# A change to a kernel

A Trainium2 kernel in raw Bass. Each change is traced through the code before it is run; then its result is given, and at the end why.

## The inputs

From the reference program:

~~~python
D_MODEL = 1024
BATCH = 1
SEQ = 256
DEPTH = 1
CONV_WIDTH = 512
CONV_K = 31
HGRN_HEADS = 4
HGRN_DK = 128
HGRN_DV = 128
HGRN_KW = HGRN_HEADS * HGRN_DK
HGRN_VW = HGRN_HEADS * HGRN_DV
CHUNK = 64
MEM_LEN = 256
XA_HEADS = 4
XA_HEAD_DIM = D_MODEL // XA_HEADS
N_GROUPS = 4
EXPERTS_PER_GROUP = 8
N_EXPERTS = N_GROUPS * EXPERTS_PER_GROUP
TOP_K = 2
D_FF = 512
EPS = 1e-6
ROUTER_BIAS_SCALE = 0.01
_COLS = (CONV_WIDTH, CONV_WIDTH, HGRN_KW, HGRN_KW, HGRN_VW, HGRN_VW, D_MODEL, D_MODEL)
IN_COLS = sum(_COLS)
SPLITS = [sum(_COLS[:i]) for i in range(1, len(_COLS))]
DEPTH_2 = 2
GRID_W = 64
CTX_LEN = 256
HEAD_DIM = 64
NA_HEADS = D_MODEL // 2 // HEAD_DIM
NA_WIN_ROWS = 8
NA_WIN_COLS = 16
DIFF_HEAD_DIM = 64
DIFF_V_DIM = 2 * DIFF_HEAD_DIM
DIFF_HEADS = D_MODEL // 2 // DIFF_V_DIM
NA_WIDTH = NA_HEADS * HEAD_DIM
DIFF_QK_WIDTH = DIFF_HEADS * 2 * DIFF_HEAD_DIM
DIFF_V_WIDTH = DIFF_HEADS * DIFF_V_DIM
ATTN_OUT_WIDTH = NA_WIDTH + DIFF_V_WIDTH
CONV_WIDTH_2 = 3
def setup_inputs(seed=0):
    out = dict(first_inputs(seed))
    for name, value in second_inputs(seed + 1).items():
        if name != "x":
            out[name + "_2"] = value
    return out
def setup_inputs(seed=0):
    import zlib
    import numpy as np
    out = dict(_drawn_inputs(seed))
    spreads = {}
    factors = {'norm_mix_g': 2.85,
     'conv_ln_b': 13.709,
     'hgrn_onorm_g': 5.743,
     'norm_xa_g': 8.0,
     'norm_mem_g': 3.864,
     'router_group_b': 64.0,
     'router_expert_b': 21.376,
     'na_rpb_2': 4.899,
     'conv_b': 8.0,
     'conv_ln_g': 8.0,
     'norm_ffn_g': 8.0}
    for name, (base, spread) in spreads.items():
        noise = np.random.default_rng([zlib.crc32(name.encode()), seed]).standard_normal(out[name].shape)
        drawn = base * np.exp(spread * noise) if base else spread * noise
        out[name] = jnp.asarray(drawn.astype(out[name].dtype))
    for name, factor in factors.items():
        out[name] = (out[name] * factor).astype(out[name].dtype)
    return out
~~~

## The kernel

This version passes the check below. Parts that the changes do not touch are left out, as marked.

~~~python
from contextlib import ExitStack
import concourse.bass as bass
from concourse import mybir
F32 = mybir.dt.float32
U32 = mybir.dt.uint32
I32 = mybir.dt.int32
F32R = mybir.dt.float32r
ALU = mybir.AluOpType
ACT = mybir.ActivationFunctionType
AX = mybir.AxisListType
P = 128
T = 256
TT = T // P
D = 1024
KC = D // P
CW = 512
# ... lines 17 to 21 left out
GROUPS, PER_GROUP = 4, 8
EXPERTS = GROUPS * PER_GROUP
FF = 512
PLACES = 64
PAIRS, QUADS = 8, 4
EX_TURNS = PAIRS + QUADS
ORDERED = 2 * PAIRS
# ... lines 29 to 31 left out
NMOD = 9
NAH, HD = 8, 64
DH = 4
GRID = 64
# ... lines 36 to 40 left out
VECTORS = 2 * NMOD
MOD_IN, MOD_LEVELS = 7, 12
BATCH = 4
TURNS = MOD_LEVELS // BATCH + VECTORS - MOD_LEVELS
# ... lines 45 to 81 left out
R_CONVB, R_LNG, R_LNB, R_LB, R_ONORM, R_SUBLN, R_NG2, R_C, R_CCTX, R_END = 32, 36, 40, 44, 52, 53, 54, 102, 110, 118
# ... lines 83 to 85 left out
SCRATCH = 14336
def program(nc, x_in, mem, norm_mix_g, w_in, conv_w, conv_b, conv_ln_g, conv_ln_b, conv_w_out, hgrn_lb_logits,
# ... lines 88 to 93 left out
    with ctx:
        def sb(name, shape, dt=F32):
            return ctx.enter_context(nc.sbuf_tensor(name, shape, dt))
# ... lines 97 to 122 left out
        ht = sb("ht", [P, KC, KEYS])
        scratch = sb("scratch", [P, SCRATCH])
        ring = sb("ring", [P, RING, UNIT])
        x = sb("x", [P, TT, D])
        side = sb("side", [P, 2, TT * D])
        cx = side[:, 0, :].rearrange("p (t d) -> p t d", t=TT)
# ... lines 129 to 135 stand in the diff
        eps = sb("eps", [P, 1])
        overflow = sb("overflow", [P, 1], I32)
        order = sb("order", [P, EXPERTS], I32)
        ss = sb("ss", [P, TT])
        std = sb("std", [P, TT])
        rstd = sb("rstd", [P, TT])
        router_w = sb("router_w", [P, KC, GROUPS + EXPERTS])
        router_b = sb("router_b", [P, GROUPS + EXPERTS])
        comb = sb("comb", [P, TT, EXPERTS])
        mod = sb("mod", [P, 2, NMOD, 2, KC])
        mod_scale = sb("mod_scale", [P, 8, KC])
        silu_c = sb("silu_c", [P, KC, 32 + 2 * BATCH - 2])
        small = sb("small", [P, 96])
# ... lines 149 to 155 left out
        lo = ctx.enter_context(nc.psum_tensor("lo", [P, 4, 512], F32))
        hi = ctx.enter_context(nc.psum_tensor("hi", [P, 4, 512], F32))
        ident, flip8, rot = mats[:, 0, :], mats[:, 1, :], mats[:, 2, :]
        def part(at, *shape):
            n = 1
            for s in shape:
                n *= s
            v = scratch[:, at:at + n]
            if len(shape) == 1:
                return v
            if len(shape) == 2:
                return v.rearrange("p (a b) -> p a b", a=shape[0])
            return v.rearrange("p (a b c) -> p a b c", a=shape[0], b=shape[1])
# ... lines 169 to 331 left out
        oN = part(4224, CC, T)
        reset = part(0, CC * T)
        merged = side[:, 1, :].rearrange("p (c t) -> p c t", c=KC)
        LEVELS = 7
        xq, xk, xv = part(4096, KC, T), part(6144, KC, T), part(0, TT, D)
        xp, xpt, xo = part(2048, XH, TT, T), part(12 * D, 2, 2, T), part(4096, KC, T)
        sg, ub, sq = part(12288, 2, T), part(12800, 2, T), part(13312, 2, T)
        rstd_x, rstd_c = part(13824, T), part(14080, T)
        first_squares, ADDS = sg[:, 0], KC - 2
        lg = part(4096, TT, GROUPS + EXPERTS)
        hg, onehot, weighted = part(0, KC, 2 * PLACES), part(1024, TT, 2, PLACES), part(1280, TT, 2, PLACES)
# ... lines 343 to 351 stand in the diff
            return m // BATCH if m < MOD_LEVELS else MOD_LEVELS // BATCH + m - MOD_LEVELS
        def first_of(m):
            return m // BATCH * BATCH if m < MOD_LEVELS else m
        mrow = [(part(13440 + P + PLACES, 2 * T), tmp[:])[turn_of(m) % 2 if m < MOD_LEVELS else m % 2] for m in range(VECTORS)]
        mrow[16] = part(12288, 2 * T)
# ... lines 357 to 363 stand in the diff
        qb = kept[:, 2048:3072].rearrange("p (h n) -> p h n", h=CC)
        ap_, apt = part(12288, 4, KEYS), htpart(3072, 2, 4 * P)
        rawq, rtmp = part(12288, CC, T), part(13312, CC, T)
        dO, dsq = (unit_of(U_ATT + 5)[:, 2048 + 1024 * a:3072 + 1024 * a].rearrange("p (h n) -> p h n", h=CC) for a in range(2))
# ... lines 368 to 372 left out
        xw = part(8192, KC, 2 * T)
# ... lines 374 to 381 left out
        cT = side[:, 0, :].rearrange("p (c t) -> p c t", c=KC)
        un = vm = merged
        u0 = ht[:, :, T:2 * T]
# ... lines 385 to 391 left out
        rms_sq, rms_ms, rms_std = (sem("rms_" + n) for n in ("sq", "ms", "std"))
# ... lines 393 to 395 left out
        rt_mm, rt_comb, rt_flag, act_in, act_out = (sem(n) for n in ("rt_mm", "rt_comb", "rt_flag", "act_in", "act_out"))
        ex_onehot, ex_weighted, ex_gathered, ex_hg, ex_sgd, ex_hd, ex_turned, ex_hTd, ex_back_turned, ex_back, ex_yd, ex_done = (
            sem("ex_" + n) for n in ("onehot", "weighted", "gathered", "hg", "sg", "h", "turned", "hT", "back_turned", "back", "y", "done"))
        dn_loaded, dn_gu, dn_sgd, dn_hd, dn_down, dn_added = (sem("dn_" + n) for n in ("loaded", "gu", "sg", "h", "down", "added"))
        moe_done, ex_wcol, ex_ylo = sem("moe_done"), sem("ex_wcol"), sem("ex_ylo")
        ex_order = sem("ex_order")
        wcol = small[:, 84:85]
        md_copied, md_turned, md_cols, md_scales = (sem("md_" + n) for n in ("copied", "turned", "cols", "scales"))
# ... lines 404 to 407 left out
        un_done, xn_hi, xn_lo = sem("un_done"), sem("xn_hi"), sem("xn_lo")
# ... lines 409 to 416 left out
        def expert_of(w, at, order="e (p k) n -> p (e k) n"):
            return w[0, at].rearrange(order, p=P)
        @block.sync
        def _(sp):
# ... lines 421 to 426 left out
            def load(n, halves):
                if n >= RING:
                    sp.wait_ge(unit_used[n % RING], n // RING)
                for dst, src in halves():
                    sp.dma_start(dst, src).then_inc(unit_loaded[n % RING], 16)
# ... lines 432 to 494 left out
            sp.wait_ge(ex_order, 1)
# ... lines 496 to 517 left out
            for j, c in enumerate((2, 4, 0, 3, 5, 1)):
# ... lines 519 to 522 left out
            for t in range(TT):
                sp.wait_ge(out_ready, 2 * t + 2)
                sp.dma_start(out[0, t * P:t * P + P, :], xn[:, t, :]).then_inc(out_stored, 16)
            sp.wait_ge(out_stored, 16 * TT)
# ... lines 527 to 533 stand in the diff
            pool.dma_start(router_b[:, 0:GROUPS], router_group_b[0].partition_broadcast(P)).then_inc(consts_loaded, 16)
            pool.dma_start(router_b[:, GROUPS:], router_expert_b[0].partition_broadcast(P)).then_inc(consts_loaded, 16)
            pool.wait_ge(norm_turned, 4)
            pool.dma_start(masks, k_masks).then_inc(consts_loaded, 16)
# ... lines 538 to 542 left out
            pool.wait_ge(md_scales, 1)
            for dst, src in ((cos, k_rope[:, 0, :]), (sin, k_rope[:, 1, :])):
                pool.dma_start(dst, src).then_inc(rope_loaded, 16)
            pool.wait_ge(ex_turned, EX_TURNS)
            for dst, src in ((window, k_window), (lam_in, diff_lambda_2[0].partition_broadcast(P))):
                pool.dma_start(dst, src).then_inc(rope_loaded, 16)
# ... lines 549 to 561 left out
            for t in range(TT):
                for r in range(2):
                    for a in range(T // GRID):
                        src = bass.AP(rpb_pad.tensor, (7 + a - 2 * t - r) * P, [[1, GRID], [15 * P, NAH], [1, GRID]])
                        pool.dma_start(bias[GRID * r:GRID * r + GRID, t::2, GRID * a:GRID * a + GRID], src).then_inc(bias_loaded, 16)
# ... lines 567 to 571 left out
        def _(act):
            link = Link(act, act_chain)
            def col(r, n=1, t=0):
                return cols[:, t, r:r + n]
            def norm_stats(r, src, turned=0, ready=None, squares=xn, halves=range(TT)):
# ... lines 577 to 580 left out
                for t in halves:
                    if ready:
                        act.wait_ge(ready[0], TT * ready[1] - TT + t + 1)
                    act.activation(squares[:, t, :], src[:, t, :], ACT.Square, accum_out=ss[:, t:t + 1]).then_inc(norm_sq, 1)
# ... lines 585 to 596 left out
            act.dma_start(rows[R_NG2:R_C, 0, :], norm_g_2.rearrange("l j (c p) -> (l j c) p", p=P)).then_inc(rows_loaded, 16)
# ... lines 598 to 601 left out
            def in_round(q):
# ... lines 603 to 607 left out
                act.activation(home, w, ACT.Copy).then_inc(in_hi, 1)
# ... lines 609 to 613 left out
            for c in range(KC):
                act.wait_ge(norm_turned, c // 2 + 1)
                act.activation(x_split[:, 0, c], hi[:, c // 2, (c % 2) * T:(c % 2 + 1) * T], ACT.Identity, scale=col(R_MIX + c)).then_inc(norm_ready, 1)
            in_round(1)
            in_round(2)
            act.activation(silu_c[:, :, 2 * BATCH - 2], col(R_C, KC), ACT.Silu).then_inc(col_math, 1)
            act.activation(silu_c[:, :, 2 * BATCH - 1], col(R_CCTX, KC), ACT.Silu).then_inc(col_math, 1)
            act.activation(lbc[:, 0, :], small[:, 0:CC], ACT.Sigmoid).then_inc(col_math, 1)
            def mod_copied(m):
                wait_used(act, u_mod(m) + 1)
                act.activation(mrow[m], mbank[m], ACT.Copy).then_inc(md_copied, 1)
            def mod_cols(m):
                act.wait_ge(md_turned, turn_of(m) + 1)
                at = 2 * KC * first_of(m)
                act.activation(mod[:].rearrange("p l m v c -> p (l m v c)")[:, at:2 * KC * (m + 1)], tbank[m][:, 0:2 * KC * (m + 1) - at], ACT.Copy).then_inc(md_cols, 1)
            for j in range(10):
                for q in range(4 * j + 3, min(4 * j + 6, IN_PIECES)):
                    in_round(q)
                if j in (1, 2, 3, 5):
                    src, dst, fun, done = {1: (lo[:, 2:4, :], cg_sig, ACT.Sigmoid, mix_cg), 2: (lo[:, 0:2, :], qT, ACT.Silu, mix_q),
# ... lines 634 to 686 left out
            act.activation(eb[0], eb[0], ACT.Exp, scale=-0.5).then_inc(rms_std, 1)
            mx_round(4)
            act.wait_ge(mix_math, 3)
            act.activation(o_hi[:], oN, ACT.Copy).then_inc(mx_xhi, 1)
# ... lines 691 to 693 left out
            for h in range(2):
                act.wait_ge(mix_math, 5 + h)
                act.activation(both_hi[:, 4 * h:4 * h + 4], merged[:, 4 * h:4 * h + 4], ACT.Copy).then_inc(mx_xhi, 1)
# ... lines 697 to 702 left out
            def round_up(n, w, dst, step):
# ... lines 704 to 706 left out
                act.activation(dst, w, ACT.Copy).then_inc(gs_hi, 1)
            def round_down(n, w, b, step):
# ... lines 709 to 711 left out
                act.activation(d_split[:, b, 0], w, ACT.Copy).then_inc(ds_hi, 1)
            def round_x(rows, ready=None):
                for h in range(2):
                    if ready:
                        act.wait_ge(ready, 2 * h + 2)
                    act.activation(x_split[:, 0, 4 * h:4 * h + 4], rows[:, 4 * h:4 * h + 4], ACT.Copy).then_inc(xs_hi, 1)
# ... lines 718 to 735 left out
            act.activation(xq[:, 0:4, :], lo[:, 0:2, :], ACT.Copy).then_inc(xa_q, 1)
# ... lines 737 to 741 left out
            act.activation(xq[:, 4:8, :], lo[:, 2:4, :], ACT.Copy).then_inc(xa_q, 1)
# ... lines 743 to 746 left out
            act.activation(xv[:, :, 0:512], lo[:, 0:2, :], ACT.Copy).then_inc(xa_v, 1)
# ... lines 748 to 755 left out
            for h in range(XH):
                act.wait_ge(sc_t, h + 1)
                act.activation(xpt[:, h % 2], lo[:, h % 2, :], ACT.Copy).then_inc(sc_pt, 1)
# ... lines 759 to 763 left out
            norm_out(3, 0, moe_gain)
            mod_cols(16)
            act.wait_ge(fm_turned, 1)
            act.activation(cT, hi[:, :, :], ACT.Copy).then_inc(fm_copied, 1)
            act.wait_ge(fm_copied, 1)
            act.activation(u0, cT, ACT.Square).then_inc(rms_sq, 1)
            mod_copied(17)
            act.wait_ge(rms_ms, 3)
            act.activation(rstd_c, hi[:, 0, 0:T], ACT.Sqrt, bias=eps[:], scale=P / D).then_inc(rms_std, 1)
            mod_cols(17)
            act.wait_ge(act_in, 1)
# ... lines 775 to 780 stand in the diff
                act.activation(ex_sg, lo[:, 0, :], ACT.Silu).then_inc(ex_sgd, 1)
            def expert_turned(i):
                act.wait_ge(ex_turned, i + 1)
                act.activation(ex_hT, lo[:, 0, :], ACT.Copy).then_inc(ex_hTd, 1)
# ... lines 785 to 787 left out
                act.activation(summed, lo[:, 1, 0:T], ACT.Copy, accum_out=wcol).then_inc(ex_wcol, 1)
            def expert_out(i):
# ... lines 790 to 792 left out
                for h in range(2):
                    act.activation(y_split[:, 0, h * 512:h * 512 + 512], lo[:, 2 + h, :], ACT.Copy, scale=wcol).then_inc(ex_yd, 1)
            def round_piece(q):
# ... lines 796 to 800 left out
                for n, w, k in parts:
                    act.activation(wp[:, q % SLOTS, 0, k:k + w.shape[1], :], w, ACT.Copy).then_inc(piece_hi, 2 // len(parts))
            def early_round(q):
# ... lines 804 to 807 left out
                act.activation(home, w, ACT.Copy).then_inc(piece_hi, 2)
            def early_hidden(tile):
                act.wait_ge(h_mul, tile + 1)
                act.activation(hs[:, tile % 8, 0], ub[:, tile % 2], ACT.Copy).then_inc(h_hi, 1)
# ... lines 812 to 822 left out
            for i in range(PAIRS):
                if i == 2:
                    act.wait_ge(md_scales, 1)
                    for c in range(KC):
                        act.wait_ge(un_done, c + 1)
                        act.activation(xs[:, c, 0], u0[:, c], ACT.Identity, bias=mod[:, 0, 0, 1, c:c + 1], scale=1.0).then_inc(xn_hi, 1)
# ... lines 829 to 833 left out
            with act.If(act.value_load(overflow[0:1, 0:1], min_val=0, max_val=1)):
# ... lines 835 to 838 left out
                act.wait_ge(dn_added, EXPERTS + 1)
                act.wait_ge(dn_down, EXPERTS)
# ... lines 841 to 866 left out
            def norm_hi(use, c, shift, dst, src):
                act.wait_ge(un_done, KC * use + c + 1)
                act.activation(dst, src, ACT.Identity, bias=shift[:, c:c + 1], scale=1.0).then_inc(xn_hi, 1)
            def hidden_hi(f, s):
                act.wait_ge(h_mul, FTILES * f + s + 1)
                act.activation(hs[:, s % 8, 0], ub[:, s % 2], ACT.Copy).then_inc(h_hi, 1)
# ... lines 873 to 883 left out
            def squares(use, d, e):
# ... lines 885 to 890 left out
                src = cT if use == 0 else xT
# ... lines 892 to 1076 left out
        def _(pe):
            def mm(dst, lhsT, rhs, start=True, stop=True, **kw):
                return pe.matmul(dst, lhsT, rhs, start=start, stop=stop, **kw)
# ... lines 1080 to 1302 left out
            pe.wait_ge(md_cols, turn_of(15) + 1)
# ... lines 1304 to 1354 left out
            ins.then_inc(rt_mm, 1)
            mod_turn(16)
            pe.wait_ge(ctx_loaded, 16)
            for t in range(TT):
                for c in range(KC):
                    ins = pe.transpose(hi[:, c // 2, (c % 2) * T + t * P:(c % 2) * T + t * P + P], cx[:, t, c * P:c * P + P], ident)
# ... lines 1361 to 1363 left out
            for c in range(KC):
                ins = mm(hi[:, 0, 0:T], means[:, 1, :], u0[:, c, :], c == 0, c == KC - 1)
            ins.then_inc(rms_ms, 1)
            mod_turn(17)
            keep_busy(hi[:, 1], 4)
            pe.wait_ge(rt_comb, 1)
            ranks, counts = lo[:, 1, 0:TT * EXPERTS].rearrange("p (t n) -> p t n", t=TT), lo[:, 1, TT * EXPERTS:(TT + 1) * EXPERTS]
            mm(ranks[:, 0, :], before_me, chosen[:, 0, :])
# ... lines 1372 to 1381 stand in the diff
                        ins.then_inc(ex_gathered, 1)
            def scatter(i):
                for t in range(TT):
                    for h in range(2):
                        for a in range(2):
                            ins = mm(hi[:, 2 * t + h, :], back_r[:, t * P:t * P + P], y_split[:, a, h * 512:h * 512 + 512], i + a == 0, i == EX_TURNS - 1 and a == 1,
# ... lines 1388 to 1394 stand in the diff
                         tile_position=(0, width * e), skip_group_check=True)
                return ins
            def expert_up(i, bank, half):
                count = experts_in(i)
                for pair in range(count // 2):
                    wait_unit(pe, u_expert(i, bank, half, pair))
                for k in range(4):
                    for e in range(count):
                        n = u_expert(i, bank, half, e // 2)
                        ins = places(i, e, n, bank, hg[:, 4 * half + k, :], expert_cols(n, e % 2)[:, k, :], half + k == 0, half == 1 and k == 3)
# ... lines 1405 to 1426 left out
            def expert_downs(i):
                pe.wait_ge(ex_hTd, i + 1)
                if i + 1 < EX_TURNS:
                    pe.wait_ge(ex_hg, 2 * i + 4)
# ... lines 1431 to 1479 left out
                        ins = mm(hi[:, h, :], back_r[:, t * P:t * P + P], y_split[:, a, h * 512:h * 512 + 512], a == 0, a == 1, skip_group_check=True)
                ins.then_inc(ex_done, 1)
            for i in range(PAIRS):
# ... lines 1483 to 1488 stand in the diff
                expert_up(i, 1, 1)
                if i:
                    pe.wait_ge(ex_ylo, 2 * i)
                    if i == 1:
                        pe.wait_ge(rms_std, 3)
                    scatter(i - 1)
                pe.wait_ge(ex_onehot, i + 2)
                gather()
# ... lines 1497 to 1503 left out
            with pe.If(pe.value_load(overflow[0:1, 0:1], min_val=0, max_val=1)):
                pe.wait_ge(x_ready, 2 * TT + 1)
                pe.wait_ge(ex_hg, 2 * PAIRS + 2)
# ... lines 1507 to 1528 left out
                pe.wait_ge(dn_added, EXPERTS + 1)
            for i in range(PAIRS, EX_TURNS):
# ... lines 1531 to 1538 left out
                pe.wait_ge(ex_hg, 2 * i + 2)
# ... lines 1540 to 1857 left out
        def _(dve):
            link = Link(dve, dve_chain)
            tt, ts, stt = dve.tensor_tensor, dve.tensor_scalar, dve.scalar_tensor_tensor
            def col(r, n=1, t=0):
                return cols[:, t, r:r + n]
# ... lines 1863 to 2101 left out
            for h in range(XH):
# ... lines 2103 to 2105 left out
                ts(nm, mx, -XD ** -0.5, None, ALU.mult).then_inc(sc_nm, 1)
# ... lines 2107 to 2109 left out
            for h in range(XH):
# ... lines 2111 to 2113 left out
                for t in range(TT):
                    ts(xp[:, h, t, :], xp[:, h, t, :], r[:, t:t + 1], None, ALU.mult).then_inc(sc_p, 1)
# ... lines 2116 to 2124 left out
            dve.wait_ge(rt_mm, 1)
# ... lines 2126 to 2140 left out
            tt(shifted, groups, gmax.broadcast_to([P, TT, GROUPS]), ALU.subtract).then_inc(act_in, 1)
# ... lines 2142 to 2151 left out
            tt(small[:, 32:34].unsqueeze(2), m2, m1, ALU.subtract).then_inc(act_in, 1)
            dve.wait_ge(act_out, 1)
            link(dve.tensor_reduce(gsum, gexp, AX.X, ALU.add))
            link(dve.reciprocal(gp, gsum))
            dve.wait_ge(act_out, 2)
# ... lines 2157 to 2165 left out
            for t in range(TT):
                ins = tt(comb4[:, t], ghot[:, t].unsqueeze(2).broadcast_to([P, GROUPS, PER_GROUP]),
                         both[:, t].unsqueeze(1).broadcast_to([P, GROUPS, PER_GROUP]), ALU.mult)
# ... lines 2169 to 2171 left out
            ts(chosen, comb[:, :, :], 0.0, float(CW), ALU.is_gt, ALU.mult).then_inc(rt_comb, 1)
            link(dve.memset(place, -1.0))
            dve.wait_ge(rt_mm, 2)
            ranks = lo[:, 1, 0:TT * EXPERTS].rearrange("p (t n) -> p t n", t=TT)
            link(stt(count, ranks, 1.0, chosen, ALU.add, ALU.mult))
            link(ts(place[:, :, 0:EXPERTS], count, 1.0 / CW, -1.0, ALU.mult, ALU.add))
            def one_hots(i, of, at):
                count = experts_in(i)
                width = P // count
# ... lines 2181 to 2236 stand in the diff
                width = P // many
                dve.wait_ge(ex_onehot, i + 1)
                if i:
                    dve.wait_ge(ex_back_turned, i)
                by_place = (v.rearrange("p t e s -> p t (e s)").rearrange("p t (e s) -> p t e s", e=many) for v in (weighted, onehot))
                tt(*by_place, comb_by[:, :, at:at + many].unsqueeze(3).broadcast_to([P, TT, many, width]), ALU.mult).then_inc(ex_weighted, 1)
                dve.wait_ge(ex_weighted, i + 1)
                if i + 1 < EX_TURNS:
                    one_hots(i + 1, place_by, first_expert(i + 1))
# ... lines 2246 to 2254 left out
            def expert_back(i):
                dve.wait_ge(ex_wcol, i + 1)
                ts(back_r[:], summed, 0.0, None, ALU.is_gt).then_inc(ex_back, 1)
            def expert_rest(i):
                for h in range(2):
                    dve.wait_ge(ex_yd, 2 * i + h + 1)
                    y_hi, y_lo = (y_split[:, a, h * 512:h * 512 + 512] for a in range(2))
                    stt(y_lo, lo[:, 2 + h, :], wcol, y_hi.bitcast(F32), ALU.mult, ALU.subtract).then_inc(ex_ylo, 1)
# ... lines 2263 to 2271 left out
            def early_rest(q):
                dve.wait_ge(piece_hi, 2 * q + 2)
                _, w, home, rest = early_weights(q)
                tt(rest, w, home.bitcast(F32), ALU.subtract).then_inc(piece_lo, 2)
# ... lines 2276 to 2278 left out
            def early_lo(tile):
                dve.wait_ge(h_hi, tile + 1)
                tt(hs[:, tile % 8, 1], ub[:, tile % 2], hs[:, tile % 8, 0].bitcast(F32), ALU.subtract).then_inc(h_lo, 1)
            def early_added(q, d, bank):
                dve.wait_ge(piece_done, q + 1)
                stt(cT[:, d], bank, mod[:, 0, 2, 1, d:d + 1], cT[:, d], ALU.mult, ALU.add).then_inc(ev_done, 1)
            def early_piece(q, ahead):
# ... lines 2286 to 2291 left out
                        early_added(q, 2 * d + e, early_bank(q)[:, e])
                if ahead:
                    early_rest(q + 2)
                if a == 1:
# ... lines 2296 to 2301 stand in the diff
                        stt(xs[:, c, 1], u0[:, c], mod[:, 0, 0, 1, c:c + 1], xs[:, c, 0].bitcast(F32), ALU.add, ALU.subtract).then_inc(xn_lo, 1)
                expert_hidden(i)
                gathered_next(i)
                expert_back(i)
# ... lines 2306 to 2309 left out
            with dve.If(dve.value_load(overflow[0:1, 0:1], min_val=0, max_val=1)):
                tt(chosen, place[:, :, 0:EXPERTS], spill.unsqueeze(1).broadcast_to([P, TT, EXPERTS]), ALU.add).then_inc(rt_flag, 1)
                dve.wait_ge(rt_flag, 3)
                ts(chosen, chosen, float(PLACES), None, ALU.is_ge).then_inc(rt_flag, 1)
                dve.wait_ge(rt_flag, 4)
                dve.wait_ge(x_ready, 2 * TT + 1)
                tt(comb[:, :, :], comb[:, :, :], chosen, ALU.mult).then_inc(dn_added, 1)
                dve.wait_ge(norm_turned, 17)
                tt(dn_x, hi[:, :, :].rearrange("p a (b t) -> p (a b) t", b=2), moe_gain.unsqueeze(2).broadcast_to([P, KC, T]), ALU.mult).then_inc(norm_ready, 1)
# ... lines 2319 to 2329 left out
                dve.wait_ge(dn_added, EXPERTS + 1)
                dve.wait_ge(dn_down, EXPERTS)
# ... lines 2332 to 2367 left out
            def scaled(dst, src, c, scale, rstd_of_all):
                stt(dst, src[:, c], scale[:, c:c + 1], rstd_of_all, ALU.mult, ALU.mult).then_inc(un_done, 1)
            def norm_lo(use, c, shift, src=un):
                dve.wait_ge(xn_hi, KC * use + c + 1)
                stt(xs[:, c, 1], src[:, c], shift[:, c:c + 1], xs[:, c, 0].bitcast(F32), ALU.add, ALU.subtract).then_inc(xn_lo, 1)
            def inverse(use, dst):
                dve.wait_ge(sd_done, use + 1)
                dve.reciprocal(dst, dst).then_inc(rs_done, 1)
# ... lines 2376 to 2384 left out
            def hidden_lo(f, s):
                dve.wait_ge(h_hi, FTILES * f + s + 1)
                tt(hs[:, s % 8, 1], ub[:, s % 2], hs[:, s % 8, 0].bitcast(F32), ALU.subtract).then_inc(h_lo, 1)
# ... lines 2388 to 2404 left out
            def added(q, e, d, dst, g, late):
                dve.wait_ge(piece_done, q + d + 1)
                if late and d == KC - 1 and e + d + 1 < E_FFN[4] + 3 * KC:
                    stt(dst[:, d], hi[:, d % 4, 0:T], g[:, d:d + 1], dst[:, d], ALU.mult, ALU.add).then_inc(ev_done, 1)
# ... lines 2409 to 2411 left out
                stt(dst[:, d], hi[:, d % 4, 0:T], g[:, d:d + 1], dst[:, d], ALU.mult, ALU.add).then_inc(ev_half, 1)
# ... lines 2413 to 2415 left out
                stt(dst[:, d], hi[:, d % 4, T:2 * T], g[:, d:d + 1], dst[:, d], ALU.mult, ALU.add).then_inc(ev_done, 1)
# ... lines 2417 to 2436 left out
            for t in range(TT):
                stt(x[:, t, :], x[:, t, :], rstd[:, t:t + 1], gate_b[:], ALU.mult, ALU.mult).then_inc(xg_ready, 1)
# ... lines 2439 to 2444 left out
            for d in range(KC):
                if d == 1:
                    dve.wait_ge(rms_std, 4)
# ... lines 2448 to 2463 left out
            def att_lo(q):
                dve.wait_ge(at_whi, q + 1)
                w, home, rest = att_weights(q)
                tt(rest, w, home.bitcast(F32), ALU.subtract).then_inc(at_wlo, 1)
# ... lines 2468 to 2472 left out
            for c in range(KC + 1):
                if c < KC:
                    scaled(xw[:, c, 0:T], xT, c, mod_scale[:, 2], rstd_x)
                if c:
                    dve.wait_ge(xn_hi, 3 * KC + c)
                    stt(hs[:, c - 1, 0], xw[:, c - 1, 0:T], mod[:, 0, 3, 0, c - 1:c], xs[:, c - 1, 0].bitcast(F32), ALU.add, ALU.subtract).then_inc(at_xlo, 1)
            att_lo(3)
            att_lo(4)
            for c in range(KC):
                stt(hs[:, c, 1], un[:, c], mod[:, 0, 3, 1, c:c + 1], xs[:, c, 1].bitcast(F32), ALU.add, ALU.subtract).then_inc(at_xlo, 1)
# ... lines 2483 to 2486 left out
            dve.tensor_reduce(small[:, 40:42], lam_in[:, 0::2, :], AX.X, ALU.add).then_inc(act_in, 1)
# ... lines 2488 to 2490 left out
            dve.tensor_copy(va, lo[:, :, :]).then_inc(at_math, 1)
            for q in range(15, 18):
                att_lo(q)
            dve.wait_ge(bias_loaded, 16 * 16)
# ... lines 2495 to 2501 stand in the diff
            cosb, sinb = (a.unsqueeze(1).broadcast_to([P, CC, T]) for a in (cos, sin))
            dve.wait_ge(at_rot, 1)
            link(tt(rawq, rawq, cosb, ALU.mult))
            link(tt(rtmp, lo[:, 0:2, :].rearrange("p a (b t) -> p (a b) t", b=2), sinb, ALU.mult))
# ... lines 2506 to 2514 left out
            def att_max(i):
# ... lines 2516 to 2518 left out
                ts(small[:, 48 + b:50 + b], small[:, 56 + b:58 + b], -HD ** -0.5, None, ALU.mult).then_inc(sc_nm, 1)
            def att_scale(i):
# ... lines 2521 to 2524 left out
                if UNITS[i][0] == "n":
                    for k in range(2):
                        ts(ap_[:, b + k, :], ap_[:, b + k, :], r[:, k:k + 1], None, ALU.mult).then_inc(sc_p, 1)
                else:
                    link(ts(ap_[:, b + 1, :], ap_[:, b + 1, :], r[:, 1:2], lam, ALU.mult, ALU.mult))
                    stt(ap_[:, b, :], ap_[:, b, :], r[:, 0:1], ap_[:, b + 1, :], ALU.mult, ALU.subtract).then_inc(sc_p, 2)
# ... lines 2531 to 2546 left out
            def merged_lo(n, chunks):
                dve.wait_ge(at_mhi, n)
                tt(hs[:, chunks, 1, :], mergeT[:, chunks, :], hs[:, chunks, 0, :].bitcast(F32), ALU.subtract).then_inc(at_mlo, 1)
# ... lines 2550 to 2553 left out
            dve.wait_ge(rms_std, 5)
            dve.wait_ge(df_o, DH)
            stt(mergeT[:, CC:KC, :], dO, subln[:], dsq, ALU.mult, ALU.mult).then_inc(df_n, 1)
# ... lines 2557 to 2573 left out
            def cm_hidden_lo(c):
                dve.wait_ge(xs_hi, 6 + c + 1)
                tt(hs[:, c, 1], vm[:, c], hs[:, c, 0].bitcast(F32), ALU.subtract).then_inc(xs_lo, 1)
            for c in range(KC):
# ... lines 2578 to 2583 left out
                dve.tensor_reduce(ub[:, c % 2], both_halves((i + 1) % 4), AX.X, ALU.add).then_inc(cm_out, 1)
# ... lines 2585 to 2606 left out
            dve.tensor_reduce(ss[:], small[:, 0:TT * KC].rearrange("p (t d) -> p t d", t=TT), AX.X, ALU.add).then_inc(act_in, 1)
            dve.wait_ge(rms_std, 6)
            link(dve.reciprocal(rstd[:], std[:]))
            dve.wait_ge(gain_loaded, 32)
            for t in range(TT):
                dst, gain = (v.rearrange("p (j b n) -> p b j n", b=2, n=P) for v in (xn[:, t, :], gate_b[:]))
                for b in range(2):
                    ps = lo[:, 2 * t + b, :].rearrange("p (j n) -> p j n", n=P)
                    stt(dst[:, b], ps, rstd[:, t:t + 1], gain[:, b], ALU.mult, ALU.mult).then_inc(out_ready, 1)
# ... lines 2616 to 2621 left out
def constants():
# ... lines 2623 to 2631 left out
    masks = np.zeros((P, 8, P), f)
    masks[:, 0] = np.eye(P)
# ... lines 2634 to 2637 left out
    inv = f(10000.0) ** (-np.arange(n_freq, dtype=f) / f(n_freq))
    tok = np.arange(T)
    ang = np.concatenate([(tok // GRID).astype(f)[:, None] * inv, (tok % GRID).astype(f)[:, None] * inv], axis=-1)
    rope = np.zeros((P, 2, T), f)
    pair = np.arange(P) % HD // 2
    rope[:, 0], rope[:, 1] = np.cos(ang).T[pair], np.sin(ang).T[pair]
    qc = GRID - 1 - np.arange(P) % GRID
# ... lines 2645 to 2656 stand in the diff
    return {"k_mats": mats, "k_masks": masks, "k_rope": rope, "k_window": window, "k_desc": desc, "k_rank": rank}
def kernel(**inputs):
    import numpy as _np
    import concourse.bacc as _bacc
# ... lines 2661 to 2668 left out
    for name in _INS + ["k_mats", "k_masks", "k_rope", "k_window", "k_desc", "k_rank"]:
# ... lines 2670 to 2676 left out
~~~

## The check

Each version is built for the chip and then run in the instruction-level simulator with its race detector on. The run must end, and the outputs must be finite and agree with the reference within bounds. A version can fail by a data race, a semaphore race, a deadlock, NaN or inf, wrong values, a read of memory that it has not written, or a refusal by the build. The simulator fills memory that was never written with NaN and refuses most reads of bytes that still belong to an earlier tile. The race detector takes semaphore waits and drains, with what follows from them, as order. Queue order serves between TensorE's matmuls and transposes, except in the row-tile case below; on another engine it does not order a compute instruction's write after an earlier compute instruction's read, whatever the distance. It also counts as data races, when nothing orders them, two engines on one PSUM bank and 32-partition quadrant, reads included; two matmuls from different row tiles of one tiling mode into one bank and quadrant; and two Pool instructions in which different Q7 cores both read or both write the same 16 partitions, the cores being counted from each operand's start partition. A wait on an engine's compute instruction covers its earlier compute instructions. Most reads of SBUF or PSUM bytes last written under another tensor's name are refused, padding included.

## Change 1, to the kernel above

~~~diff
--- before.py
+++ after.py
@@ -129,7 +129,7 @@
         xn = side[:, 1, :].rearrange("p (t d) -> p t d", t=TT)
         gate_b = sb("gate_b", [P, D])
         mats = sb("mats", [P, 3, P])
-        desc = sb("desc", [P, PER_GROUP + 4 * BATCH + KC])
+        desc = sb("desc", [P, PER_GROUP + 4 * BATCH + EXPERTS + 2 + KC])
         cols = sb("cols", [P, 4, P])
         means = sb("means", [P, 2, P])
         tmp = sb("tmp", [P, 512])
@@ -343,9 +343,14 @@
         ex_sg, ex_h, ex_hT, summed = part(1536, FF), tmp[:], part(2048, 4, 2 * PLACES), part(3584, T)
         place, chosen, count = part(4608, TT, EXPERTS + 2), part(4736, TT, EXPERTS), part(4800, TT, EXPERTS)
         before_me, numbers = part(13440, P), part(13440 + P, PLACES)
-        key, rank, spill, in_order = (part(4352 + EXPERTS * k, EXPERTS) for k in range(4))
-        place_by, comb_by, tallied = part(4480, TT, EXPERTS), part(4544, TT, EXPERTS), part(3840, EXPERTS)
-        above, taken, masked = part(8192, EXPERTS, EXPERTS), part(9216, EXPERTS, EXPERTS), part(10240, EXPERTS, EXPERTS)
+        key, spill, tallied = part(4352, EXPERTS), part(4416, EXPERTS), part(3840, EXPERTS)
+        by_rank = part(4480, 2 * TT, EXPERTS)
+        place_by, comb_by = by_rank[:, 0:TT], by_rank[:, TT:2 * TT]
+        beneath, picked, numbered, above = (part(8192 + EXPERTS * k, EXPERTS)[0:EXPERTS] for k in range(4))
+        key_col, rank_col = part(8320, 2)[0:EXPERTS, 0:1], part(8320, 2)[0:EXPERTS, 1:2]
+        turned_by, in_columns = part(8448, 2 * TT, P)[0:EXPERTS], hi[0:EXPERTS, 2, :].rearrange("p (a t) -> p a t", a=2 * TT)
+        count_col, order_row, rank_row = hi[0:EXPERTS, 1, 0:1], hi[:, 1, EXPERTS:2 * EXPERTS], hi[:, 1, 2 * EXPERTS:3 * EXPERTS]
+        in_ranks = hi[:, 3, 0:2 * TT * EXPERTS].rearrange("p (a n) -> p a n", a=2 * TT)
         dn_w, dn_x = part(5120, UNIT), part(9216, KC, T)
         dn_sg, dn_h = part(11264, 4, T), part(12288, 4, T)
         def turn_of(m):
@@ -357,7 +362,10 @@
         mbank = [hi[:, m // BATCH % 2, :] for m in range(MOD_LEVELS)] + [lo[:, 1, :], lo[:, 2, :], lo[:, 3, :], lo[:, 2, :], lo[:, 2, :], lo[:, 3, :]]
         tbank = mbank
         fold = desc[:, PER_GROUP:PER_GROUP + 4 * BATCH]
-        moe_gain = desc[:, PER_GROUP + 4 * BATCH:PER_GROUP + 4 * BATCH + KC]
+        ROW_KEYS = PER_GROUP + 4 * BATCH
+        COL_KEYS = ROW_KEYS + EXPERTS
+        row_keys, col_key, col_number = desc[:, ROW_KEYS:COL_KEYS], desc[0:EXPERTS, COL_KEYS:COL_KEYS + 1], desc[0:EXPERTS, COL_KEYS + 1:COL_KEYS + 2]
+        moe_gain = desc[:, COL_KEYS + 2:COL_KEYS + 2 + KC]
         qa, kaT, va = part(0, CC, T), part(2048, CC, KEYS), part(6144, 4, CW)
         kept, vb = unit_of(U_ATT + 4), as_rows(U_ATT + 5)[:, 0:2, :].rearrange("p a n -> p (a n)").rearrange("p (c n) -> p c n", c=4)
         kbT = kept[:, 0:CC * KEYS].rearrange("p (h n) -> p h n", h=CC)
@@ -527,7 +535,7 @@
         @block.gpsimd
         def _(pool):
             pool.wait_ge(rows_loaded, 16 * 17)
-            for dst, src in ((desc[:, 0:PER_GROUP + 4 * BATCH], k_desc), (moe_gain, norm_ffn_g[0].rearrange("(p c) -> p c", p=P)), (scratch[:, 13440:13440 + P + PLACES], k_rank)):
+            for dst, src in ((desc[:, 0:COL_KEYS + 2], k_desc), (moe_gain, norm_ffn_g[0].rearrange("(p c) -> p c", p=P)), (scratch[:, 13440:13440 + P + PLACES], k_rank)):
                 pool.dma_start(dst, src).then_inc(consts_loaded, 16)
             pool.dma_start(router_w[:, :, 0:GROUPS], router_group_w[0].rearrange("(p k) n -> p k n", p=P)).then_inc(consts_loaded, 16)
             pool.dma_start(router_w[:, :, GROUPS:], router_expert_w[0].rearrange("(p k) n -> p k n", p=P)).then_inc(consts_loaded, 16)
@@ -775,6 +783,8 @@
             act.activation(part(4200, TT, GROUPS), part(4192, TT, GROUPS), ACT.Exp).then_inc(act_out, 1)
             act.wait_ge(act_in, 2)
             act.activation(small[:, 34:36], small[:, 32:34], ACT.Exp).then_inc(act_out, 1)
+            act.wait_ge(rt_mm, 4)
+            act.activation(turned_by, in_columns, ACT.Copy).then_inc(act_out, 1)
             def expert_silu(i):
                 for pair in range(experts_in(i) // 2):
                     wait_used(act, u_expert(i, 0, 1, pair))
@@ -1372,10 +1382,14 @@
             mm(ranks[:, 1, :], before_me, chosen[:, 1, :], True, False)
             mm(ranks[:, 1, :], means[:, 0, :], chosen[:, 0, :], False, True)
             for t in range(TT):
-                ins = mm(counts, means[:, 0, :], chosen[:, t, :], t == 0, t == 1)
+                mm(counts, means[:, 0, :], chosen[:, t, :], t == 0, t == 1)
+            for t in range(TT):
+                ins = mm(count_col, chosen[:, t, :], means[:, 0, 0:1], t == 0, t == 1)
             ins.then_inc(rt_mm, 1)
-            def gather():
-                for c in range(KC):
+            for t in range(TT):
+                pe.transpose(in_columns[:, TT + t, :], comb[:, t, :], ident)
+            def gather(chunks=range(KC)):
+                for c in chunks:
                     for t in range(TT):
                         ins = mm(lo[:, 2 + c // 4, (c % 4) * P:(c % 4 + 1) * P], xn[:, t, c * P:c * P + P], onehot[:, t], t == 0, t == 1)
                     if c % 4 == 3:
@@ -1388,7 +1402,14 @@
                                      skip_group_check=True)
                 return ins
             pe.wait_ge(ex_onehot, 1)
-            gather()
+            gather(range(4))
+            pe.wait_ge(rt_comb, 2)
+            mm(order_row, means[0:EXPERTS, 0, :], numbered).then_inc(rt_mm, 1)
+            gather(range(4, KC))
+            for t in range(TT):
+                ins = pe.transpose(in_columns[:, t, :], place[:, t, 0:EXPERTS], ident)
+            pe.wait_ge(rt_comb, 3)
+            mm(rank_row, means[0:EXPERTS, 0, :], beneath).then_inc(rt_mm, 1)
             def places(i, e, n, bank, lhsT, rhs, first, last):
                 width = P // experts_in(i)
                 ins = mm(lo[width * e:width * e + width, bank, :], lhsT[:, width * e:width * e + width], rhs, first, last,
@@ -1483,6 +1504,11 @@
                 pe.wait_ge(ex_hg, 2 * i + 2)
                 expert_up(i, 0, 0)
                 expert_up(i, 0, 1)
+                if i == 0:
+                    pe.wait_ge(act_out, 3)
+                    for a in range(2 * TT):
+                        ins = mm(in_ranks[:, a, :], turned_by[:, a, :], picked)
+                    ins.then_inc(rt_mm, 1)
                 if i:
                     pe.wait_ge(ex_back, i)
                 expert_up(i, 1, 0)
@@ -2181,56 +2207,55 @@
                 tt(onehot.rearrange("p t e s -> p t (e s)").rearrange("p t (e s) -> p t e s", e=count),
                    numbers[:, 0:width].unsqueeze(1).unsqueeze(1).broadcast_to([P, TT, count, width]),
                    of[:, :, at:at + count].unsqueeze(3).broadcast_to([P, TT, count, width]), ALU.is_equal).then_inc(ex_onehot, 1)
+            def gathered_half(i, j):
+                dve.wait_ge(ex_gathered, 2 * i + j + 1)
+                tt(hg[:, 4 * j:4 * j + 4, :], lo[:, 2 + j, :].rearrange("p (c s) -> p c s", c=4),
+                   moe_gain[:, 4 * j:4 * j + 4].unsqueeze(2).broadcast_to([P, 4, 2 * PLACES]), ALU.mult).then_inc(ex_hg, 1)
             def gathered(i):
                 for j in range(2):
-                    dve.wait_ge(ex_gathered, 2 * i + j + 1)
-                    tt(hg[:, 4 * j:4 * j + 4, :], lo[:, 2 + j, :].rearrange("p (c s) -> p c s", c=4),
-                       moe_gain[:, 4 * j:4 * j + 4].unsqueeze(2).broadcast_to([P, 4, 2 * PLACES]), ALU.mult).then_inc(ex_hg, 1)
+                    gathered_half(i, j)
             one_hots(0, place, 0)
-            counts, first_numbers = lo[:, 1, TT * EXPERTS:(TT + 1) * EXPERTS], numbers[:, 0:EXPERTS]
-            def by_rank(v):
-                return v.unsqueeze(2).broadcast_to([P, EXPERTS, EXPERTS])
-            def by_expert(v):
-                return v.unsqueeze(1).broadcast_to([P, EXPERTS, EXPERTS])
-            link(dve.tensor_copy(tallied, counts))
-            link(stt(key, tallied, float(PLACES), first_numbers, ALU.mult, ALU.subtract))
-            for e in (0, 1):
-                link(ts(key[:, e:e + 1], key[:, e:e + 1], (2 - e) * 1.0e6, None, ALU.add))
-            link(tt(above, by_expert(key), by_rank(key), ALU.is_gt))
-            link(dve.tensor_reduce(rank, above, AX.X, ALU.add))
-            link(tt(taken, by_rank(first_numbers), by_expert(rank), ALU.is_equal))
-            link(tt(masked, taken, by_expert(first_numbers), ALU.mult))
-            link(dve.tensor_reduce(in_order, masked, AX.X, ALU.add))
-            dve.tensor_copy(order[:], in_order).then_inc(ex_order, 1)
-            gathered(0)
-            link(ts(spill, rank, float(ORDERED), float(PLACES // 2), ALU.is_ge, ALU.mult))
+            counts, first_numbers = lo[:, 1, TT * EXPERTS:(TT + 1) * EXPERTS], numbers[0:EXPERTS, 0:EXPERTS]
+            link(stt(key, counts, float(PLACES), row_keys, ALU.mult, ALU.add))
+            link(stt(key_col, count_col, float(PLACES), col_key, ALU.mult, ALU.add))
+            link(ts(above, key[0:EXPERTS], key_col, None, ALU.is_gt))
+            link(dve.tensor_reduce(rank_col, above, AX.X, ALU.add))
+            ts(numbered, first_numbers, rank_col, col_number, ALU.is_equal, ALU.mult).then_inc(rt_comb, 1)
+            ts(picked, first_numbers, rank_col, None, ALU.is_equal)
+            ts(beneath, key[0:EXPERTS], key_col, float(CW), ALU.is_lt, ALU.mult).then_inc(rt_comb, 1)
+            dve.tensor_copy(tallied, counts)
+            gathered_half(0, 0)
+            dve.wait_ge(rt_mm, 3)
+            dve.tensor_copy(order[:], order_row).then_inc(ex_order, 1)
+            gathered_half(0, 1)
+            dve.wait_ge(rt_mm, 4)
+            link(ts(spill, rank_row, float(ORDERED), float(PLACES // 2), ALU.is_ge, ALU.mult))
             link(tt(key, tallied, spill, ALU.add))
             link(dve.tensor_reduce(small[:, 80:81], key, AX.X, ALU.max))
             ts(small[:, 81:82], small[:, 80:81], float(PLACES), None, ALU.is_gt).then_inc(rt_flag, 1)
             dve.wait_ge(rt_flag, 1)
             dve.tensor_copy(overflow[:], small[:, 81:82]).then_inc(rt_flag, 1)
-            for src, dst in ((place[:, :, 0:EXPERTS], place_by), (comb[:, :, :], comb_by)):
-                for t in range(TT):
-                    link(tt(masked, taken, by_expert(src[:, t]), ALU.mult))
-                    link(dve.tensor_reduce(dst[:, t], masked, AX.X, ALU.add))
-            dve.wait_ge(rms_std, 3)
-            link(dve.reciprocal(rstd_c, rstd_c))
-            dve.wait_ge(md_cols, TURNS)
-            for l in range(2):
-                for v in range(2):
-                    m = mod[:, l, :, v, :]
-                    ins = tt(m, m, cols[:, 2 + l, 0:NMOD * KC].rearrange("p (m c) -> p m c", c=KC), ALU.add)
-                    link(ins)
-            for l in range(2):
-                for m in (2, 8):
-                    link(ts(mod[:, l, m], mod[:, l, m], 0.5, None, ALU.mult))
-            uses = [(0, 0, 1, 1), (0, 0, 1, 0), (0, 1, 4, 0), (0, 1, 4, 1), (0, 2, 7, 0), (1, 0, 1, 0), (1, 1, 4, 0), (1, 2, 7, 0)]
-            for k, (l, j, m, v) in enumerate(uses):
-                ins = stt(mod_scale[:, k, :], mod[:, l, m, v, :], 1.0, col(R_NG2 + (3 * l + j) * KC, KC), ALU.add, ALU.mult)
-            ins.then_inc(md_scales, 1)
-            dve.wait_ge(md_scales, 1)
-            for c in range(KC):
-                stt(u0[:, c], cT[:, c], mod_scale[:, 0, c:c + 1], rstd_c, ALU.mult, ALU.mult).then_inc(un_done, 1)
+            dve.wait_ge(rt_mm, 5)
+            link(dve.tensor_copy(by_rank, in_ranks))
+            def context_rows():
+                dve.wait_ge(rms_std, 3)
+                link(dve.reciprocal(rstd_c, rstd_c))
+                dve.wait_ge(md_cols, TURNS)
+                for l in range(2):
+                    for v in range(2):
+                        m = mod[:, l, :, v, :]
+                        ins = tt(m, m, cols[:, 2 + l, 0:NMOD * KC].rearrange("p (m c) -> p m c", c=KC), ALU.add)
+                        link(ins)
+                for l in range(2):
+                    for m in (2, 8):
+                        link(ts(mod[:, l, m], mod[:, l, m], 0.5, None, ALU.mult))
+                uses = [(0, 0, 1, 1), (0, 0, 1, 0), (0, 1, 4, 0), (0, 1, 4, 1), (0, 2, 7, 0), (1, 0, 1, 0), (1, 1, 4, 0), (1, 2, 7, 0)]
+                for k, (l, j, m, v) in enumerate(uses):
+                    ins = stt(mod_scale[:, k, :], mod[:, l, m, v, :], 1.0, col(R_NG2 + (3 * l + j) * KC, KC), ALU.add, ALU.mult)
+                ins.then_inc(md_scales, 1)
+                dve.wait_ge(md_scales, 1)
+                for c in range(KC):
+                    stt(u0[:, c], cT[:, c], mod_scale[:, 0, c:c + 1], rstd_c, ALU.mult, ALU.mult).then_inc(un_done, 1)
             x2 = x[:, :, :].rearrange("p t (h n) -> p (t h) n", h=2)
             def expert_places(i):
                 many, at = experts_in(i), first_expert(i)
@@ -2296,6 +2321,8 @@
                     early_lo(tile)
             for i in range(PAIRS):
                 expert_places(i)
+                if i == 1:
+                    context_rows()
                 if i == 2:
                     for c in range(KC):
                         dve.wait_ge(xn_hi, c + 1)
@@ -2495,7 +2522,7 @@
             tt(bias, bias, window.unsqueeze(1).broadcast_to([P, 2 * NAH, T]), ALU.add).then_inc(na_bias, 1)
             for q in range(18, APIECES):
                 att_lo(q)
-            dve.wait_ge(act_out, 3)
+            dve.wait_ge(act_out, 4)
             lam = small[:, 44:45]
             link(tt(lam, small[:, 42:43], small[:, 43:44], ALU.subtract))
             link(ts(lam, lam, LAM_INIT, None, ALU.add))
@@ -2645,12 +2672,17 @@
     start = np.clip(qc - 8, 0, GRID - 16)
     kc = np.arange(T) % GRID
     window = np.where((kc >= start[:, None]) & (kc < start[:, None] + 16), f(0), f(-1e30)).astype(f)
-    desc = np.zeros((P, PER_GROUP + 4 * BATCH), f)
+    desc = np.zeros((P, PER_GROUP + 4 * BATCH + EXPERTS + 2), f)
     desc[:, 0:PER_GROUP] = np.arange(PER_GROUP, 0, -1)
     for q in range(BATCH):
         for h in range(2):
             for v in range(2):
                 desc[64 * h + 2 * q + v::32, PER_GROUP + 4 * q + 2 * h + v][0:2] = 1.0
+    first = PER_GROUP + 4 * BATCH
+    key = np.where(np.arange(EXPERTS) < 2, (2 - np.arange(EXPERTS)) * 1.0e6, 0.0).astype(f) - np.arange(EXPERTS, dtype=f)
+    desc[:, first:first + EXPERTS] = key
+    desc[0:EXPERTS, first + EXPERTS] = key
+    desc[0:EXPERTS, first + EXPERTS + 1] = np.arange(EXPERTS) * f(CW)
     rank = np.zeros((P, P + PLACES), f)
     rank[:, 0:P] = (s < t) / f(CW)
     rank[:, P:] = np.arange(PLACES)
~~~

### Trace

1. The hunks in order.
   - `desc` grows from 8+16+8 to 8+16+32+2+8 columns, 136 more bytes per partition.
   - Scratch views are redrawn. `beneath`, `picked`, `numbered`, `above` sit at 8192–8319, `key_col`/`rank_col` at 8320–8321, `turned_by` at 8448–8959 and `by_rank` at 4480–4607. The new PSUM views are `count_col`, `order_row`, `rank_row` (hi bank 1), `in_columns` (hi bank 2) and `in_ranks` (hi bank 3).
   - `moe_gain` moves to the end of `desc`, and the `k_desc` load widens to COL_KEYS+2 = 58 columns.
   - ACT gains a wait on `rt_mm` 4, a copy into `turned_by`, and a third `act_out`.
   - PE gains the count_col matmuls, the `comb` transposes, a split gather with `order_row`, the `place` transposes and `rank_row`.
   - PE in pair 0 waits `act_out` 3 and makes `in_ranks`.
   - DVE gets a new ranking sequence; the context block becomes `context_rows()`, called at i == 1.
   - The lambda wait goes from `act_out` 3 to 4, and the constants widen to match.

2. Constants. `desc` from `constants()` has 24+34 = 58 columns, equal to `desc[:, 0:COL_KEYS + 2]`. Row keys fill columns 24–55, column key 56 and column number 57. For `col_key`, row e holds −e plus 2e6 or 1e6 for e = 0, 1, the same value as `row_keys` in column e. The column and row keys therefore agree, and all are integers below 2^24. Ranks come out distinct. This closes.

3. Values. `numbered[e, r] = (r == rank_e) * e * 512`, and `means[0:32, 0, :]` multiplies it to give `order_row`. The earlier code already scales `chosen` by `CW` to undo that 1/CW, so `order_row[r]` is the expert number. `beneath[e, f]` is 512 where key_f < key_e. Its column sum is the number of experts above f, so it is f's rank. `picked[e, r]` selects, and `turned_by[:, a, :]` as lhsT is [32, 128], giving [128, 32] per a. `place` takes a = 0, 1 and `comb` a = 2, 3, which matches `by_rank`. Values close.

4. Who writes hi before these uses? `cT` is copied from hi by ACT before `fm_copied`; `u0` is squared after it, and PE's mean matmuls use that square. `keep_busy(hi[:, 1], 4)` is PE itself, in queue order. ACT's `rstd_c` square root reads hi bank 0 only. Banks 1–3 are free when the new code starts.

5. Is `count_col` on bank 1 ordered against its reader? `ins.then_inc(rt_mm, 1)` now sits on the last count_col matmul, and DVE waits `rt_mm` 2 before `key_col`. PE's next bank 1 write, `mm(order_row, ...)`, follows `pe.wait_ge(rt_comb, 2)`, raised by `numbered`, which comes after `key_col` on DVE through `link`. Ordered.

6. Next comes the second reader on bank 1. Is DVE's read of `order_row` finished before PE writes `rank_row`? Both are columns of `hi[:, 1, ...]`: 32:64 and 64:96 of one bank, over all four quadrants.
   - PE: `mm(order_row, ...).then_inc(rt_mm, 1)` makes `rt_mm` 3; then `gather(range(4, KC))`, two transposes into bank 2, `pe.wait_ge(rt_comb, 3)`, and `mm(rank_row, ...)`.
   - DVE: `numbered` (rt_comb 2), `picked`, `beneath` with `.then_inc(rt_comb, 1)` (rt_comb 3), `tensor_copy(tallied, counts)`, `gathered_half(0, 0)`, `dve.wait_ge(rt_mm, 3)`, then `dve.tensor_copy(order[:], order_row).then_inc(ex_order, 1)`.
   The increment to `rt_comb` 3 is on `beneath`, three DVE instructions before the order copy. Meeting it says nothing about that copy.

7. Could another wait on PE close it? The printed `gather` has matmuls and `then_inc(ex_gathered, 1)` on every fourth c, with no wait. The transposes take `place`, ready at `ex_onehot` 1, already met. `ex_order` is waited on by sync only in the printed lines. From the other side, DVE waits `rt_mm` 3 before the copy and `rt_mm` 4 only after `gathered_half(0, 1)`, so the copy is not placed after `rank_row` either. The pair is unordered in both directions. The PSUM page of the Trainium skill states that a TensorE write and a VectorE read of one bank and quadrant collide even on disjoint columns, without any arbitration. The check counts it as a race.

8. The remaining PSUM traffic. ACT reads `in_columns` (bank 2) after `rt_mm` 4, and `rank_row` comes after the transposes on PE, so all four transposes are done. `in_ranks` writes bank 3 after `act_out` 3, and DVE reads it after `rt_mm` 5. DVE's `rank_row` read follows `rt_mm` 4, and PE's following hi writes are to bank 3. `scatter(0)` overwrites hi at i = 1, after `gather()` in pair 0 waited `ex_onehot` 2, which DVE raises after the `by_rank` copy. These close.

9. DVE same-engine order: `key`, `key_col`, `above` and `rank_col` are linked. `picked` is covered for PE by a later increment: `beneath` raises `rt_comb` 3 after it. `key` is rewritten after a link on `spill`, behind `beneath`'s read. `tallied` is read after that same link. `lo` bank 1, read for `tallied`, is overwritten only after `ex_hg` 2, which is later on DVE.

10. `context_rows` at i == 1: ACT waits `md_scales` at its i == 2, and DVE raises it within i == 1 without needing that ACT step. PE's `rms_std` 3 wait depends on ACT's earlier square root. No cycle appears in the printed lines. `act_out` gains one early increment, and the lambda threshold rises to 4.

11. Legality: transposes and matmuls with 32 rows start at partition 0, DVE's two-input `key_col` takes only one tensor input from PSUM, and `in_ranks` is 128 fp32 columns in one bank. `desc` growth is 136 bytes.

12. Weighing: numbers, shapes, waits elsewhere and space hold up. The one fault is hi bank 1, where PE's `rank_row` matmul and DVE's `tensor_copy(order[:], order_row)` have no semaphore path between them on any schedule. The forecast is a reported PSUM bank conflict, met early, at the router and before the first expert pair.

Verdict before the run: it fails with a data race (chance of passing: 6 in 100).

### Result

The version failed with a data race.

~~~text
PsumBankConflict: PSUM bank conflict (core 0): PE WRITE(hi) and the earlier DVE READ(hi) both use PSUM bank 5, partitions 0-31, and nothing orders them: the earlier instruction is DVE instruction #415 and engine PE is only synchronized with DVE instructions through #412.
Prior Instruction I-18385 : DVE TensorCopy wait:S[rt_mm]>=3 out=[dt.int32@order_set:[[32, 128], [1, 32]]] in=[dt.float32@hi_set+544:[[2048, 128], [1, 32]]]  update:S[ex_order]++1
Current Instruction I-7749 :  PE Matmult wait:S[rt_comb]>=3 out=[dt.float32@hi_set+576:[[2048, 128], [1, 32]]] in=[dt.float32@scratch_set+8192:[[14336, 32], [1, 32]], dt.float32@means_set:[[256, 32], [1, 128]]] start_tensor_calc=True stop_tensor_calc=True tile_size=(32, 128) tile_position=(0, 0)  update:S[rt_mm]++1
~~~

## Trying a fix

Steps 6 and 7 found this fault. DVE instruction #415 is `tensor_copy(order[:], order_row)`; `pe.wait_ge(rt_comb, 3)` reaches only #412, `beneath`. The `rank_row` matmul needs the copy's own increment, `ex_order` 1, before it writes the same bank.

~~~diff
--- before.py
+++ after.py
@@ -1410,4 +1410,5 @@
                 ins = pe.transpose(in_columns[:, t, :], place[:, t, 0:EXPERTS], ident)
             pe.wait_ge(rt_comb, 3)
+            pe.wait_ge(ex_order, 1)
             mm(rank_row, means[0:EXPERTS, 0, :], beneath).then_inc(rt_mm, 1)
             def places(i, e, n, bank, lhsT, rhs, first, last):
~~~

The matmul now follows the copy that read `order_row`. No cycle arises: the copy needs `ex_gathered` 1 and `rt_mm` 3, and PE raises both before the new wait. `ex_order` has one printed increment, so the sync engine's wait keeps its count. No space changes. The printed accesses to hi banks 2 and 3 already have waits. The remaining risk is a second fault, hidden until now, from the moved `context_rows()` or the reused scratch in left-out lines. Chance of passing: 84 in 100.

The patched version passed the check.

The check found no further fault; the patched version was not run on a chip. The patch cures the fault, since `order_row` is now read before its bank is written again. It gives up the overlap of the `rank_row` matmul with `gathered_half(0, 0)` and the order copy. The wait for `rt_comb` 3 is now implied by the new one. A separate bank whose readers are done is another place to mend.

## Why change 1 failed

The deciding rule, in the PSUM page of the Trainium skill and in the message, is that two engines may not use one bank and quadrant together, even on disjoint columns. Before the change the order was worked out in scratch from `rank`, so DVE read no ranking result in `hi` and PE wrote none there. A run on a chip could go wrong if the matmul and the copy overlap in time: that page reports `PSUM_COLLISION` and wrong read data for overlapping accesses.

The trace in hindsight. The forecast was right: a data race, met at the router before the first expert pair. Step 6 decided it, and step 7 rightly found no other wait on PE and no order from DVE's side.

Step 3 rests on `means[:, 0, :]` holding 1/CW, whose definition is left out; it infers this from the scaling of `chosen`. Step 10 judges the absence of a cycle from printed lines only. The trace named no second fault. The patched version keeps the ranking arithmetic and `context_rows()` at i == 1, so its pass settles those doubts for the simulator, not for the chip.

To carry over. When new results of one engine are packed into columns of one PSUM bank, check that each later write there is ordered with the other engine's read of the earlier columns wherever the two share a quadrant. A wait for a semaphore raised before that read does not place the write after it.
